# A change to a kernel

A Trainium2 kernel in Tile. Each change is traced through the code before it is run; then its result is given, and at the end why.

## The inputs

From the reference program:

~~~python
D_MODEL = 1024
BATCH = 1
SEQ = 512
DEPTH = 2
GRID_W = 64
CTX_LEN = 256
HEAD_DIM = 64
ATTN_W = D_MODEL // 2
N_Q_HEADS = ATTN_W // HEAD_DIM
N_KV_HEADS = max(1, N_Q_HEADS // 4)
GQA_GROUP = N_Q_HEADS // N_KV_HEADS
KV_W = N_KV_HEADS * HEAD_DIM
ROPE_AXIS_DIM = HEAD_DIM // 2
ROPE_THETA = 10000.0
Q_BLOCK = 128
FOURIER_W = D_MODEL // 4
FOURIER_GROUPS = 4
FOURIER_GROUP_DIM = FOURIER_W // FOURIER_GROUPS
HYENA_W = D_MODEL - ATTN_W - FOURIER_W
HYENA_BANDS = 16
HYENA_EMB = 1 + 2 * HYENA_BANDS
HYENA_FILTER_W = 64
HYENA_FAST_DECAY = 0.3
HYENA_SLOW_DECAY = 1.5
HYENA_TARGET = 1e-2
MIX_W = ATTN_W + FOURIER_W + HYENA_W
Q0 = 0
K0 = ATTN_W
V0 = K0 + KV_W
F0 = V0 + KV_W
H0 = F0 + FOURIER_W
IN_W = H0 + 3 * HYENA_W
D_FF = int(math.ceil(8 * D_MODEL / 3 / 128)) * 128
NORM_EPS = 1e-6
DEPTH_2 = 1
N_HEADS_DIL = D_MODEL // (2 * HEAD_DIM)
N_HEADS_NA = D_MODEL // (2 * HEAD_DIM)
WIDTH_DIL = N_HEADS_DIL * HEAD_DIM
WIDTH_NA = N_HEADS_NA * HEAD_DIM
NA_Q_ROWS = 4
def setup_inputs(seed=0):
    out = dict(first_inputs(seed))
    for name, value in second_inputs(seed + 1).items():
        if name != "x":
            out[name + "_2"] = value
    return out
def setup_inputs(seed=0):
    import zlib
    import numpy as np
    out = dict(_drawn_inputs(seed))
    spreads = {}
    factors = {'g_q': 8.0,
     'g_k': 8.0,
     'b_hy_conv': 7.871,
     'hy_b1': 2.955,
     'hy_fr1': 8.0,
     'hy_b2': 3.051,
     'hy_fr2': 8.0,
     'b_ffn_conv': 2.693,
     'g_out_dil_2': 3.976,
     'g_out_na_2': 4.962,
     'norm_ffn_g_2': 3.495,
     'b_group_2': 8.0,
     'b_router_2': 8.0,
     'norm_final_g_2': 2.915}
    for name, (base, spread) in spreads.items():
        noise = np.random.default_rng([zlib.crc32(name.encode()), seed]).standard_normal(out[name].shape)
        drawn = base * np.exp(spread * noise) if base else spread * noise
        out[name] = jnp.asarray(drawn.astype(out[name].dtype))
    for name, factor in factors.items():
        out[name] = (out[name] * factor).astype(out[name].dtype)
    return out
~~~

## The kernel

This version passes the check below. Parts that the changes do not touch are left out, as marked.

~~~python
import math
from collections import deque
from contextlib import contextmanager
import numpy as np
import concourse.bass as bass
import concourse.tile as tile
from concourse import mybir
F32 = mybir.dt.float32
F32R = mybir.dt.float32r
I32 = mybir.dt.int32
BF16 = mybir.dt.bfloat16
AF = mybir.ActivationFunctionType
# ... lines 13 to 33 left out
def consts():
# ... lines 35 to 87 left out
    rp = np.stack([cos, sin], 0).astype(f).reshape(2, 4, 128, 64)
# ... lines 89 to 114 left out
    def add(s, name, a):
        a = np.asarray(a)
        if a.shape[0] < 128:
            a = np.concatenate([a, np.zeros((128 - a.shape[0],) + a.shape[1:], a.dtype)], 0)
        s.off[name] = (s.n, a.shape[1])
        s.parts.append(a)
        s.n += a.shape[1]
# ... lines 122 to 126 left out
    I = {k: np.asarray(v) for k, v in I.items()}
# ... lines 128 to 201 left out
class FM:
    def __init__(s, K, nb, c=True, name="f"):
# ... lines 204 to 217 left out
    def part(s, p, kb, g):
        return s.xb(p, kb) if g == "x" else s.cb(p, kb)
# ... lines 220 to 225 left out
class Kern:
    def __init__(K, tc, A, off, out, dbg=None):
        K.tc, K.nc, K.A, K.off, K.out = tc, tc.nc, A, off, out
        K.dbg = dbg or {}
        K.n = 0
        K.bal = 0.0
        K.gate = None
        K.marks = []
    def pg(K, shape, dt, name):
        return K.pp.tile(shape, dt, tag="pg", name=name)
    def bank(K, shape, dt=F32, name="ps", tag="b"):
        return K.ps.tile(shape, dt, tag=tag, name=name, bufs=K.PS[tag])
    @contextmanager
    def psum(K, **tags):
        with K.tc.tile_pool(name="ps", bufs=1, space=PSUM, reuse_waits="tile") as K.ps:
            K.PS = tags
            yield
    def sm(K, shape, name, dt=F32, bufs=4):
        return K.sp.tile(shape, dt, tag=name, name=name, bufs=bufs)
    def t2(K, shape, name, dt=F32):
        return K.sq.tile(shape, dt, tag="t2", name=name, bufs=K.B_t2)
    def te(K, shape, name, dt=F32):
        return K.sq.tile(shape, dt, tag="te", name=name, bufs=K.B_te)
    def v(K, name, a=0, b=None):
# ... lines 250 to 260 left out
        K.lastmm = mm(out, st[1], mv[0], start=False, stop=stop)
    def wload(K, src, pg=None, off=None, pool=False):
        nc = K.nc
        raw = K.wp.tile([128, 1024], F32, tag="raw", name="raw", bufs=K.NRAW)
# ... lines 265 to 274 left out
        (nc.gpsimd if pool else nc.vector).tensor_tensor(lo, raw, hi.bitcast(F32), op=ALU.subtract)
# ... lines 276 to 279 left out
    def split(K, hi, lo, src, eng=None):
        nc = K.nc
        nc.scalar.activation(hi, src, AF.Copy)
        (eng or nc.vector).tensor_tensor(lo, src, hi.bitcast(F32), op=ALU.subtract)
    def rsqrt(K, v, n, mul, add, name="rs", bufs=4):
        nc = K.nc
        s = K.sm([128, n], name + "s", bufs=bufs)
        nc.vector.tensor_scalar(s, v, mul, add, op0=ALU.mult, op1=ALU.add)
# ... lines 288 to 290 left out
    def setup(K):
        nc, A = K.nc, K.A
        nv = A["cv"].shape[1]
        K.cv = K.cp.tile([128, nv], F32, name="cv")
        nc.sync.dma_start(K.cv, A["cv"])
        K.ident = K.cp.tile([128, 128], F32, name="ident")
        nc.sync.dma_start(K.ident, A["ident"])
        K.identr = K.cp.tile([128, 128], F32R, name="identr")
        nc.vector.tensor_copy(K.identr, K.ident)
        K.nf = 0
        K.sgn = K.cp.tile([128, 19], F32, name="sgn")
        nc.sync.dma_start(K.sgn, A["sgn"])
        K.alt = K.cp.tile([128, 4, 4], F32R, name="alt")
        nc.vector.tensor_copy(K.alt.rearrange("p a b -> p (a b)"), K.sgn[:, 0:16])
        K.hyrn = [[None, None], [None, None]]
        K.hyk = [[None, None], [None, None]]
        K.hyq = [[None, None], [None, None]]
        K.cs = K.cp.tile([128, 8, 32], F32, name="cs")
# ... lines 309 to 311 left out
        K.mhalf = K.cp.tile([128, 16], F32, name="mhalf")
        nc.vector.memset(K.mhalf, -0.5)
        K.md = [[K.dp.tile([2, 1024], F32, name=f"md{i}{g}") if g in (2, 5) else None for g in range(6)] for i in range(2)]
        K.mc = [[None if g in (2, 5) else K.cp.tile([128, 8, 2], F32, name=f"mc{i}{g}") for g in range(6)] for i in range(2)]
        K.xd = K.dp.tile([768, 1024], F32, name="xd")
    def setup3(K):
        K.rope = K.cp.tile([128, 2, 4, 64], F32, name="rope")
# ... lines 319 to 323 left out
    def mod(K, i, groups, ahead=False, tag="m"):
# ... lines 325 to 362 left out
        K.nc.scalar.activation(junk, src, AF.Square, accum_out=ss)
    def to_h(K, xs, tb0, h, cols, dst=None):
# ... lines 365 to 369 left out
        xn = []
# ... lines 371 to 376 left out
        A, B = cols
# ... lines 378 to 400 left out
    def gated(K, ins, gate=None):
# ... lines 402 to 406 left out
    def ldr(K, shape, name, src, pg=None):
# ... lines 408 to 412 left out
    def tt(K, out, a, b, op):
        K.bal += K.share
        if K.bal >= 1.0:
            K.bal -= 1.0
            K.nc.gpsimd.tensor_tensor(out, a, b, op=op)
        else:
            K.nc.vector.tensor_tensor(out, a, b, op=op)
    def butterfly(K, X, sg, names, pg=None):
        A, B = X
        pg = pg or K.pg
        Va = pg([128, 2, 2, 256], F32, names + "a")
        Vb = pg([128, 2, 2, 256], F32, names + "b")
        add, sub = ALU.add, ALU.subtract
# ... lines 426 to 433 left out
    def sums(K, P, names, pg=None):
# ... lines 435 to 446 left out
        nc.vector.tensor_scalar(a, ps, b, fr, op0=ALU.add, op1=ALU.mult)
# ... lines 448 to 457 left out
    def whi(K, shape, dt, name):
        return K.wp.tile(shape, dt, tag="whi", name=name, bufs=K.NW)
    def wlo(K, shape, dt, name):
        return K.wp.tile(shape, dt, tag="wlo", name=name, bufs=K.NW)
# ... lines 462 to 502 left out
    def filter(K, i, g, h2, w3, dec, hf):
# ... lines 504 to 541 left out
        ae = K.te([128, 512], "altr")[:nb]
        nc.scalar.activation(ae, alt, AF.Copy)
        fin = K.bank([128, 24], name="fin")
# ... lines 545 to 554 left out
        K.hyrn[i][g] = rn
# ... lines 556 to 559 left out
        K.hyq[i][g] = e
# ... lines 561 to 567 left out
        if nb == 4:
            V = K.butterfly(K.sums(Fs, "ksum", K.whi), 1, "kv", K.whi)
        else:
# ... lines 571 to 573 left out
            V = [t]
        kd = K.dp.tile([len(V), 128, 1024], F32, name=f"hyk{i}{g}")
        K.hyk[i][g] = kd
# ... lines 577 to 581 left out
        nc.scalar.activation(dst, ps, AF.Identity, scale=w[1], bias=w[3])
        nc.vector.scalar_tensor_tensor(dst[:, 1:n], ps[:, 0:n - 1], w[0], dst[:, 1:n], op0=ALU.mult, op1=ALU.add)
        nc.vector.scalar_tensor_tensor(dst[:, 0:n - 1], ps[:, 1:n], w[2], dst[:, 0:n - 1], op0=ALU.mult, op1=ALU.add)
    def fm_prod(K, h, w, g, tag="b"):
        n = 512 if g == "x" else 256
        ps = K.bank([128, n], name="fps", tag=tag)
# ... lines 588 to 590 left out
    def mixer_in(K, i, pair, h, last):
# ... lines 592 to 626 left out
        for tb in range(6):
# ... lines 628 to 632 left out
            nc.scalar.activation(kr[tb // 4][:, tb % 4].rearrange("p h d -> p (h d)"), ps[:, 0:128], AF.Copy)
            V = q.V[0][:, tb] if tb < 4 else q.V[1][:, tb - 4]
            pv = ps[:, 128:256].rearrange("p (h d) -> p h d", d=64)
            if last:
                nc.scalar.activation(V, pv, AF.Copy)
            else:
              nc.scalar.activation(V[:, :, 0], pv, AF.Copy)
              nc.vector.tensor_tensor(V[:, :, 1], pv, V[:, :, 0].bitcast(F32), op=ALU.subtract)
# ... lines 641 to 644 left out
        K.fd = K.dp.tile([6, 128, 1024], F32, name=f"fd{i}")
        for b in range(2):
            w = K.wk(K.wload(A["win"][i, 6 + b]), 128)
            for g in gs:
# ... lines 649 to 651 left out
                K.split(hi, lo, ps)
                for p, t in enumerate((hi, lo)):
# ... lines 654 to 676 left out
        K.gate = K.lastmm
        return q
    def rot(K, z, x, tv, shape):
# ... lines 680 to 682 left out
        T, H = shape
        for hf in range(2):
            for a in range(2):
                if T == 1:
                    K.nc.gpsimd.tensor_tensor(zv[:, 0, :, a, hf], xv[:, 0, :, a, 1 - hf],
                                              tv[:, :, a, hf].to_broadcast([128, H, 16]), op=ALU.mult)
                else:
                    K.nc.gpsimd.tensor_tensor(zv[:, :, :, a, hf], xv[:, :, :, a, 1 - hf],
                                              tv[:, :, a, hf].unsqueeze(2).to_broadcast([128, T, H, 16]), op=ALU.mult)
    def q_steps(K, i, q, ps, tb, T1, T2):
# ... lines 693 to 698 left out
        def s1():
            nc.scalar.activation(x2.rearrange("p a b -> p (a b)"), ps, AF.Copy)
            nc.scalar.activation(y2.rearrange("p a b -> p (a b)"), ps, AF.Square)
            nc.vector.tensor_reduce(ss, y2, axis=AX.X, op=ALU.add)
            st["r"] = K.rsqrt(ss, 8, 1.0, 64 * EPS, "qr", bufs=2)
        def s2():
            if tb < 4:
                z = K.t2([128, 1, 8, 64], "qz")
                K.rot(z, x, T2[:, 0, tb:tb + 1], (1, 8))
                nc.vector.tensor_tensor(y2, x2, T1[:, 0, tb].unsqueeze(1).to_broadcast([128, 8, 64]), op=ALU.mult)
                nc.vector.tensor_tensor(y2, y2, z[:, 0], op=ALU.add)
            else:
                nc.vector.tensor_tensor(y2, x2, K.v(f"gq{i}").unsqueeze(1).to_broadcast([128, 8, 64]), op=ALU.mult)
            nc.vector.tensor_tensor(y2, y2, st["r"].unsqueeze(2).to_broadcast([128, 8, 64]), op=ALU.mult)
        def s3():
            c0 = (tb % 4) * 128
            for hq in range(2):
                t = K.t2([128, 4, 2, 64], "qt", F32R)
                yv = y2[:, 4 * hq:4 * hq + 4]
                nc.scalar.activation(t[:, :, 0], yv, AF.Copy)
                nc.vector.tensor_tensor(t[:, :, 1], yv, t[:, :, 0].bitcast(F32), op=ALU.subtract)
# ... lines 720 to 722 left out
                if tb < 4:
                    for b in range(2):
                        K.ev(q.Qx[2 * hq + b][:, :, c0:c0 + 128], pt[:, 2 * b:2 * b + 2].bitcast(F32))
                else:
                    K.ev(q.Qc[hq][:, :, c0:c0 + 128], pt.bitcast(F32))
        return [s1, s2, s3]
    def k_steps(K, i, q, x, c, T1, T2):
        nc = K.nc
        T = 2 if c else 4
# ... lines 732 to 735 left out
        def s1():
            nc.scalar.activation(y, x, AF.Square)
            nc.vector.tensor_reduce(ss, y, axis=AX.X, op=ALU.add)
            st["r"] = K.rsqrt(ss.rearrange("p t h -> p (t h)"), 2 * T, 1.0 / 64, EPS, "kr", bufs=2).rearrange("p (t h) -> p t h", h=2)
        def s2():
            if not c:
                z = K.t2([128, 4, 2, 64], "kz")
                K.rot(z, x, T2[:, 1], (4, 2))
                nc.vector.tensor_tensor(y, x, T1[:, 1].unsqueeze(2).to_broadcast([128, 4, 2, 64]), op=ALU.mult)
                nc.vector.tensor_tensor(y, y, z, op=ALU.add)
            else:
                g = K.v(f"gk{i}")
                nc.vector.tensor_tensor(y.rearrange("p t h d -> p (t h) d"), x.rearrange("p t h d -> p (t h) d"),
                                        g.unsqueeze(1).to_broadcast([128, 2 * T, 64]), op=ALU.mult)
            nc.vector.tensor_tensor(y, y, st["r"].unsqueeze(3).to_broadcast([128, T, 2, 64]), op=ALU.mult)
        def s3(tb):
            t = K.t2([128, 2, 2, 2, 64], "kt", F32R)
            yv = y[:, tb].unsqueeze(2).to_broadcast([128, 2, 2, 64])
            nc.scalar.activation(t[:, 0], yv, AF.Copy)
            nc.vector.tensor_tensor(t[:, 1], yv, t[:, 0].bitcast(F32), op=ALU.subtract)
# ... lines 756 to 759 left out
            for a in range(2):
                dst = ((q.KHc, q.KLc) if c else (q.KHx, q.KLx))[a]
                K.ev(dst[:, :, tb * 128:tb * 128 + 128], pt[:, 2 * a:2 * a + 2].bitcast(F32))
# ... lines 763 to 782 left out
    def ev(K, dst, src):
        K.n += 1
        if K.n % 2:
            K.nc.scalar.activation(dst, src, AF.Copy)
        else:
            K.nc.vector.tensor_copy(dst, src)
    def attn_unit(K, q, main, extra, vmain, vextra, dst, f32=False):
# ... lines 790 to 793 left out
        for j in range(2):
            n, kh, kl, bias, _ = main[j]
            s = K.bank([128, 512], name="sps", tag="S")[:, :n]
# ... lines 797 to 799 left out
            if bias is None:
                nc.vector.tensor_reduce(mx[:, 0, j:j + 1], s, axis=AX.X, op=ALU.max, negate=True)
            else:
                nc.vector.tensor_tensor_reduce(out=e, in0=s, in1=bias, scale=-1.0, scalar=1e38, op0=ALU.add, op1=ALU.min,
                                               accum_out=mx[:, 0, j:j + 1])
                s = e
            E.append(e)
            sp.append(s)
        nm = mx[:, 0]
        if extra:
            sx = K.bank([128, 2, 256], name="sxps", tag="S")
            ex = K.te([128, 2, 256], "Ex")
# ... lines 812 to 814 left out
            nc.vector.tensor_reduce(mx[:, 1], sx, axis=AX.X, op=ALU.max, negate=True)
            nm = K.sm([128, 2], "nm")
            nc.vector.tensor_tensor(nm, mx[:, 0], mx[:, 1], op=ALU.min)
        sm = K.sm([128, 2, 2], "smx")
        for j in range(2):
            nc.scalar.activation(E[j], sp[j], AF.Exp, bias=nm[:, j:j + 1], scale=1.0 if main[j][3] is None else -1.0,
                                 accum_out=sm[:, 0, j:j + 1])
        if extra:
            for j in range(2):
                nc.scalar.activation(ex[:, j], sx[:, j], AF.Exp, bias=nm[:, j:j + 1], accum_out=sm[:, 1, j:j + 1])
            nc.vector.tensor_tensor(sm[:, 0], sm[:, 0], sm[:, 1], op=ALU.add)
        rr = K.sm([128, 2], "rr")
        nc.vector.reciprocal(rr, sm[:, 0])
        nb = len(vmain)
# ... lines 829 to 835 stand in the diff
                for t, e, n in ((p[:, 0:4], E[j], 4), (p[:, 4:6], ex[:, j], 2)):
                    pt = K.bank([128, 4, 128], name="ptp", tag="T")[:, :n]
                    for b in range(n):
                        nc.tensor.transpose(pt[:, b], e[:, b * 128:b * 128 + 128], K.ident)
                    K.ev(t, pt)
                for b in range(6):
                    K.mark = nc.tensor.matmul(po[64 * j:64 * j + 64], vmain[b] if b < 4 else vextra[b - 4], p[:, b], start=b == 0, stop=b == 5, tile_position=(0, 64 * j))
            dst(po, None)
            return
        hi = K.pg([128, 4, 256], F32R, "pth")
        lo = K.pg([128, 4, 256], F32R, "ptl")
        for j in range(2):
# ... lines 848 to 850 left out
            nc.gpsimd.tensor_tensor(E[j], E[j], rr[:, j:j + 1].to_broadcast([128, n]), op=ALU.mult)
            pt = K.bank([128, 4, 128], name="ptp", tag="T")
            for b in range(nj):
                nc.tensor.transpose(pt[:, b], E[j][:, b * 128:b * 128 + 128], K.ident)
            c = slice(j * 128, j * 128 + 128)
            K.split(hi[:, o:o + nj, c], lo[:, o:o + nj, c], pt[:, :nj])
        if extra:
            for j in range(2):
                nc.gpsimd.tensor_tensor(ex[:, j], ex[:, j], rr[:, j:j + 1].to_broadcast([128, 256]), op=ALU.mult)
            pt = K.bank([128, 2, 2, 128], name="ptx", tag="T")
            for j in range(2):
                for b in range(2):
                    nc.tensor.transpose(pt[:, b, j], ex[:, j, b * 128:b * 128 + 128], K.ident)
            xl = K.pg([128, 2, 2, 256], F32R, "ptx")
            v = pt.rearrange("p b j c -> p b (j c)")
            K.split(xl[:, 0], xl[:, 1], v)
        po = K.bank([128, 256], name="po", tag="o")
        mm = []
        for b in range(nb):
            js = [j for j in range(2) if main[j][4] <= b < main[j][4] + main[j][0] // 128]
            c = slice(js[0] * 128, js[-1] * 128 + 128)
            for t in (hi, lo):
                mm.append((po[:, c], vmain[b], t[:, b, c], len(js)))
        if extra:
            for b in range(2):
                for p in range(2):
                    mm.append((po, vextra[b], xl[:, p, b], 2))
        mm.sort(key=lambda t: -t[3])
        for j, (o, v, t, _) in enumerate(mm):
            K.mark = nc.tensor.matmul(o, v, t, start=(j == 0), stop=(j == len(mm) - 1))
        t = K.t2([64, 256], "pvl")
        nc.scalar.activation(t, po[64:128], AF.Copy)
# ... lines 883 to 890 left out
    def attention(K, i, q, mixA, last):
        nc = K.nc
        V = [[[t[:, b, kvh] if last else t[:, b, kvh].rearrange("p a b -> p (a b)") for b in range(n)] for t, n in zip(q.V, (4, 2))]
             for kvh in range(2)]
        def out(hi, lo):
            def dst(a, b):
                if b is None:
                    K.split(hi, lo, a)
                    return
                f = K.t2([128, 128], "pvf")
                for hh in range(2):
                    c = slice(hh * 128, hh * 128 + 128)
                    nc.vector.tensor_tensor(f[64 * hh:64 * hh + 64], a[:, c], b[:, c], op=ALU.add)
                K.split(hi, lo, f)
            return dst
        for qb in range(4 if last else 6):
            for hp in range(4):
# ... lines 908 to 910 left out
                c = slice(qb % 4 * 128, qb % 4 * 128 + 128)
# ... lines 912 to 918 left out
    def fourier(K, i, out, last, pg, t2):
# ... lines 920 to 923 left out
        wf = t2([128, 2, 256], "wf")
        nc.sync.dma_start(wf.rearrange("p a b -> p (a b)"), A["wfour"][i])
        wr = pg([128, 2, 2, 256], F32R, "wr")
        K.split(wr[:, 0], wr[:, 1], wf)
        tf = [[K.ldr([128, 2, 384], f"tf{p}{j}", A["ftab"][2 * p + j], pg) for j in range(2)] for p in range(2)]
        W = pg([128, 2, 512], F32R, "Wh"), pg([128, 2, 512], F32R, "Wl")
        for b in range(2):
# ... lines 931 to 934 left out
            K.split(W[0][:, b], W[1][:, b], ps)
        yield
        for g in (["x"] if last else ["x", "c"]):
            nb = 4 if g == "x" else 2
            ab = []
            for r in range(nb):
                if r % 2 == 0:
                    tl = [pg([128, 2, 512], F32R, f"ab{z}") for z in range(2)]
                ps = K.bank([128, 512], name="abps")
                for b in range(2):
                    st = tuple((Fx[z][:, b] if g == "x" else Fc[:, z, b])[:, r:r + nb * 127 + 1:nb] for z in range(2))
                    K.mm3(ps, st, (W[0][:, b], W[1][:, b]), b == 0, b == 1)
                K.split(tl[0][:, r % 2], tl[1][:, r % 2], ps)
                ab.append((tl[0][:, r % 2], tl[1][:, r % 2]))
                if r % 2:
                    yield
            for ob in range(2):
# ... lines 952 to 964 left out
                y = t2([128, 512], "foy")
                if g == "x":
                    e = t2([128, 2, 256], "foe")
                    nc.scalar.activation(e[:, 0, 0:128], P[2][:, 0:128], AF.Copy)
                    nc.scalar.activation(e[:, 1], P[3], AF.Copy)
                    ac = t2([128, 2, 256], "foac")
                    nc.vector.tensor_tensor(ac[:, 0, 0:128], P[0][:, 0:128], e[:, 0, 0:128], op=ALU.add)
                    nc.vector.tensor_tensor(ac[:, 0, 128:256], P[0][:, 0:128], e[:, 0, 0:128], op=ALU.subtract)
                    nc.vector.tensor_tensor(ac[:, 1, 0:128], P[1][:, 0:128], e[:, 1, 0:128], op=ALU.add)
                    nc.vector.tensor_tensor(ac[:, 1, 128:256], P[1][:, 128:256], e[:, 1, 128:256], op=ALU.subtract)
                    nc.gpsimd.tensor_tensor(y[:, 0:256], ac[:, 0], ac[:, 1], op=ALU.add)
                    nc.vector.tensor_tensor(y[:, 256:512], ac[:, 0], ac[:, 1], op=ALU.subtract)
                else:
                    m = 2.0 ** 0.5
                    y = y[:, 0:256]
                    e = t2([128, 128], "foe")
                    nc.scalar.activation(e, P[0][:, 0:128], AF.Copy, scale=m)
                    nc.vector.scalar_tensor_tensor(y[:, 0:128], P[1][:, 0:128], m, e, op0=ALU.mult, op1=ALU.add)
                    nc.vector.scalar_tensor_tensor(y[:, 128:256], P[1][:, 0:128], -m, e, op0=ALU.mult, op1=ALU.add)
                K.split(out.part(0, ob, g), out.part(1, ob, g), y)
                yield
    def hyena(K, i, out, last, pg, t2):
# ... lines 987 to 989 left out
        for gi, g in enumerate(["x"] if last else ["x", "c"]):
# ... lines 991 to 1002 left out
            for j in range(nb // 2):
                t = pg([128, 2, 2, 256], F32, f"kt{j}")
                K.gated(nc.sync.dma_start(t.rearrange("p a b c -> p (a b c)"), K.hyk[i][gi][j]))
                kt.append(t)
            ut = [pg([128, 4, 256], F32R, f"ut{z}") for z in range(2)]
            for r in range(nb):
                ps = K.bank([128, 256], name="utp")
                for cb in range(2):
                    nc.tensor.transpose(ps[:, cb * 128:cb * 128 + 128], u[:, cb, r:r + nb * 127 + 1:nb], K.ident)
                K.split(ut[0][:, r], ut[1][:, r], ps)
# ... lines 1013 to 1015 left out
            for j in range(nb // 2):
                t = pg([128, 2, 2, 256], F32, f"us{j}")
                e = t2([128, 2, 256], "hue")
                for r in (j, j + nb // 2):
# ... lines 1020 to 1023 left out
                    if r == j:
                        nc.scalar.activation(e, ps, AF.Copy)
                nc.vector.tensor_tensor(t[:, 0], e, ps, op=ALU.add)
                nc.vector.tensor_tensor(t[:, 1], e, ps, op=ALU.subtract)
                Sm.append(t)
                yield
            V = K.butterfly(Sm, 1, "uv", pg) if nb == 4 else Sm
            yield
            for v, k in zip(V, kt):
                m = pg([128, 2, 2, 256], F32, "um")
                for j in range(2):
                    K.tt(m[:, j], v[:, j], k[:, j, 1].unsqueeze(1).to_broadcast([128, 2, 256]), ALU.mult)
                    K.tt(v[:, j], v[:, j], k[:, j, 0].unsqueeze(1).to_broadcast([128, 2, 256]), ALU.mult)
                    K.tt(v[:, j, 0], v[:, j, 0], m[:, j, 1], ALU.subtract)
                    K.tt(v[:, j, 1], v[:, j, 1], m[:, j, 0], ALU.add)
                    yield
            if nb == 4:
                Z = [V[0][:, 0], V[0][:, 1], V[1][:, 0], V[1][:, 1]]
# ... lines 1042 to 1094 left out
    def down(K, y, tbs, items, first, tag="b"):
        nc = K.nc
        n = len(items)
        for tb in tbs:
# ... lines 1099 to 1113 left out
        xs = {}
        for tb in tbs:
# ... lines 1116 to 1118 left out
    def pair(K, i, w, p, y, xs, h, G, cols, last=False):
        nc = K.nc
        tb = (2 * p, 2 * p + 1)
# ... lines 1122 to 1135 left out
        K.to_h([xs[t] for t in tb], tb[0], h, cols, ys)
# ... lines 1137 to 1186 left out
        K.gate = K.lastmm
# ... lines 1188 to 1195 left out
        K.share = 0.5 if last else 0.3
# ... lines 1197 to 1201 left out
            return tc.tile_pool(name="wp", bufs=1)
# ... lines 1203 to 1240 left out
                                K.ya = K.wp.tile([128, 1024], F32, tag="raw", name="ya", bufs=K.NRAW)
# ... lines 1242 to 1267 left out
                    return fx.tile(shape, dt, tag="ft", name=name, bufs=4)
# ... lines 1269 to 1306 left out
        K.xs = K.xload(tbs, i == 0)
        K.G = K.grows(i, 0, i == 1)
        K.down(y, tbs, [((lambda tb, b=b: (mixF if b < 2 else mixH).st(b % 2, tb)), ws[b]) for b in range(4)], False)
    def second(K, h):
        nc, A = K.nc, K.A
        y, xs, G = K.y, K.xs, K.G
        K.mf = [K.pg([128, 2, 512], F32, f"mf{b}") for b in range(4)]
        K.acc = [K.t2([128, 512], f"acc{b}") for b in range(2)]
        mix = FM(K, 8, False, "mix2")
        with K.psum(S=3, T=2, o=1, b=2):
            K.phase("win2")
            wv = [K.wk(K.wload(A["win2"][8 + j], K.px), 512) for j in range(4)]
            V = []
            for p in range(2):
                K.pair(1, 1, p, y, xs, h, G, (K.v("gm2"), None), True)
                for kb in (2 * p, 2 * p + 1):
# ... lines 1323 to 1325 left out
                    V.append(K.vsplit(ps))
# ... lines 1327 to 1332 left out
            for n in range(8):
# ... lines 1334 to 1340 left out
                if n == 7:
                    K.w2raw = []
                    for k in range(4):
                        t = K.pg([128, 1024], F32, "w2raw")
                        nc.sync.dma_start(t, A["wout2"][4 + k])
                        K.w2raw.append(t)
# ... lines 1347 to 1361 left out
                if n == 3:
                    V = []
                    for kb in range(4):
                        ps = K.bank([128, 512], name="vps")
                        for j in range(4):
                            nc.tensor.transpose(ps[:, j * 128:j * 128 + 128], vf[j][:, kb * 128:kb * 128 + 128], K.ident)
                        V.append(K.vsplit(ps))
# ... lines 1369 to 1371 left out
        ps = K.bank([128, 4], name="oss")
        for tb in range(4):
            K.nc.tensor.matmul(ps[:, tb:tb + 1], K.acc[br][:, tb * 128:tb * 128 + 128], K.sgn[:, 16:17], start=True, stop=True)
        return K.rsqrt(ps, 4, 1.0 / 512, EPS, "or")
    def out2(K, x, mix, k0, tb, ws, r):
        n = len(ws)
        for hf in range(2):
            c = slice(hf * 512, hf * 512 + 512)
# ... lines 1380 to 1383 left out
    def vsplit(K, ps):
        t = K.pg([128, 8, 2, 64], F32R, "v2")
        pv = ps.rearrange("p (h d) -> p h d", d=64)
        K.split(t[:, :, 0], t[:, :, 1], pv)
# ... lines 1388 to 1394 left out
    def vna(K, j, h, vf):
        w = K.wk(K.wload(K.A["win2"][20 + j]), 128)
        ps = K.fm_prod(h, w, "x")
# ... lines 1398 to 1400 left out
        K.nc.scalar.activation(K.loc(t), K.perm(ps), AF.Copy)
        vf.append(t)
    def mix_split(K, mix, b):
# ... lines 1404 to 1406 left out
        K.nc.scalar.activation(hi, f, AF.Copy, scale=gain)
        K.nc.vector.scalar_tensor_tensor(lo, f, gain, hi.bitcast(F32), op0=ALU.mult, op1=ALU.subtract)
    def head_steps(K, n, h, T):
        nc, A = K.nc, K.A
        br, hp = divmod(n, 4)
        T[n] = [None] * 4
        def qk(s):
# ... lines 1414 to 1416 left out
            lo = K.px([128, 2, 512], F32R, "s2l") if s else K.t2([128, 512], "qlo", F32R)
            for hh in range(2):
                r, o = slice(64 * hh, 64 * hh + 64), slice(64 - 64 * hh, 128 - 64 * hh)
# ... lines 1420 to 1423 left out
                nc.scalar.activation(hv, src, AF.Copy, scale=sc)
                nc.vector.scalar_tensor_tensor(lv, src, sc, hv.bitcast(F32), op0=ALU.mult, op1=ALU.subtract)
# ... lines 1426 to 1433 left out
        def bias():
            bt = []
            for hh in range(2):
                b = K.pg([128, 896], F32, "b2")
                if br == 0:
                    sl = 2.0 ** (-8.0 * (2 * hp + hh + 1) / 8.0)
                    nc.vector.scalar_tensor_tensor(b, K.dt[0], sl, K.dt[1], op0=ALU.mult, op1=ALU.add)
                else:
                    K.gated(nc.sync.dma_start(b, A["rpb"][2 * hp + hh]))
                bt.append(b)
            T[n][3] = bt
        return [lambda: qk(0), lambda: qk(1), bias]
    def heads(K, n, T, V, side):
# ... lines 1447 to 1451 left out
        for qp in range(2):
# ... lines 1453 to 1456 left out
            for hh in range(2):
                main = []
                k0 = 0
                for j in range(2):
# ... lines 1461 to 1466 left out
                    main.append((m, KH[:, hh, kb * 128:kb * 128 + m], KL[:, hh, kb * 128:kb * 128 + m], bt[hh][:, o:o + m], kb - k0))
                nb = 4 if br == 0 else 3
                vst = [V[k0 + b][:, 2 * hp + hh].rearrange("p a b -> p (a b)") for b in range(nb)]
                def dst(a, b, hh=hh):
                    r = slice(64 * hh, 64 * hh + 64)
# ... lines 1472 to 1478 left out
            else:
                sq = K.t2([128, 256], "pvs")
                nc.gpsimd.tensor_tensor(locv(sq), f, f, op=ALU.mult)
                nc.gpsimd.tensor_tensor(tokv(acc), tokv(acc), locv(sq), op=ALU.add)
    def second_tail(K, mix, xs):
        nc, A = K.nc, K.A
        mo = K.pg([128, 512], F32, "moec")
        nc.sync.dma_start(mo, A["moec"])
        wr = K.pg([128, 8, 20], F32, "wrt")
        nc.sync.dma_start(wr.rearrange("p k n -> p (k n)"), A["wrt"])
        nc.gpsimd.tensor_tensor(wr, wr, K.v("gf2").unsqueeze(2).to_broadcast([128, 8, 20]), op=ALU.mult)
        K.eqm = K.rp.tile([128, 256], BF16, name="eqm")
        nc.scalar.activation(K.eqm, mo[:, 128:384], AF.Copy)
        lg = K.rp.tile([128, 4, 20], F32, name="rlg")
# ... lines 1493 to 1499 stand in the diff
        ro = K.branch_norm(1)
        K.wstream(5)
        for tb in range(4):
            K.out2(xs[tb], mix, 4, tb, ws, ro[:, tb:tb + 1])
# ... lines 1504 to 1523 stand in the diff
            if tb < 3:
                nc.gpsimd.tensor_tensor(xs[tb], xs[tb], G, op=ALU.mult)
                nc.scalar.activation(xs[tb], xs[tb], AF.Copy, scale=r)
            else:
                nc.vector.scalar_tensor_tensor(xs[tb], xs[tb], r, G, op0=ALU.mult, op1=ALU.mult)
            nc.sync.dma_start(K.out[tb * 128:tb * 128 + 128, :], xs[tb])
    def route_in(K, x, tb, gf, xnd, wr, lt, lg):
        nc = K.nc
        xt = K.pg([128, 8, 128], F32, "xt")
        for h in range(2):
            ps = K.bank([128, 4, 128], name="rxt", tag="T")
            for k in range(4):
                nc.tensor.transpose(ps[:, k], x[:, (4 * h + k) * 128:(4 * h + k) * 128 + 128], K.ident)
            K.ev(xt[:, 4 * h:4 * h + 4], ps)
        for k in range(8):
            nc.tensor.matmul(lt[:, tb], xt[:, k], wr[:, k], start=(k == 0), stop=(k == 7))
        ss = K.sm([128, 1], "mss")
        K.sumsq(x, ss)
        r = K.rsqrt(ss, 1, 1.0 / D, EPS, "mr")
        nc.vector.scalar_tensor_tensor(lg[:, tb], lt[:, tb], r, K.v("bgr"), op0=ALU.mult, op1=ALU.add)
# ... lines 1544 to 1550 stand in the diff
        red = nc.vector.tensor_reduce
        def sm(shape, name, dt=F32):
            return K.rp.tile([128] + shape, dt, name=name)
        io, e16, r15, tok, dsc, wc = mo[:, 0:128], mo[:, 384:400], mo[:, 400:416], mo[:, 416:420], mo[:, 420:424], mo[:, 424:466]
        dv = dsc.unsqueeze(1).to_broadcast([128, 4, 4])
        def first_max(v, name):
            m, o, t = sm([4], name + "m"), sm([4, 4], name + "o"), sm([4], name + "t")
            red(m, v, axis=AX.X, op=ALU.max)
            tt(o, v, m.unsqueeze(2).to_broadcast([128, 4, 4]), op=ALU.is_equal)
            tt(o, o, dv, op=ALU.mult)
            red(t, o, axis=AX.X, op=ALU.max)
            tt(o, o, t.unsqueeze(2).to_broadcast([128, 4, 4]), op=ALU.is_equal)
            return m, o
        gm, go = first_max(lg[:, :, 0:4], "rg")
        ge, gw = sm([4, 4], "rge"), sm([4], "rgw")
        tt(ge, lg[:, :, 0:4], gm.unsqueeze(2).to_broadcast([128, 4, 4]), op=ALU.subtract)
        nc.scalar.activation(ge, ge, AF.Exp)
        tmp = sm([4, 4, 4], "rtmp")
        tt(tmp, lg[:, :, 4:20].rearrange("p t (g e) -> p t e g", g=4), go.unsqueeze(2).to_broadcast([128, 4, 4, 4]), op=ALU.mult)
        el = sm([4, 4], "rel")
        red(el, tmp, axis=AX.X, op=ALU.add)
        m1, o1 = first_max(el, "ra")
        e2 = sm([4, 4], "re2")
        stt(e2, o1, -1e30, el, op0=ALU.mult, op1=ALU.add)
        m2, o2 = first_max(e2, "rb")
        OH = sm([2, 4, 4, 4], "roh")
        for c, o in enumerate((o1, o2)):
            tt(OH[:, c], o.unsqueeze(2).to_broadcast([128, 4, 4, 4]), go.unsqueeze(3).to_broadcast([128, 4, 4, 4]), op=ALU.mult)
        OH = OH.rearrange("p c t g e -> p c (t g e)")
        M = sm([64], "rM", BF16)
        tt(M, OH[:, 0], OH[:, 1], op=ALU.add)
# ... lines 1582 to 1592 left out
        ts(ov, n, 128.0, None, op0=ALU.is_gt)
        stt(ov, n, 256.0, ov, op0=ALU.is_gt, op1=ALU.add)
        stt(ov, n, 384.0, ov, op0=ALU.is_gt, op1=ALU.add)
        a = o
        for j, d in enumerate((1, 2, 4, 8)):
            b = sm([32], f"rp{j}")
            nc.vector.memset(b[:, 0:16], 0.0)
            tt(b[:, 16:32], a[:, 16:32], a[:, 16 - d:32 - d], op=ALU.add)
# ... lines 1601 to 1603 left out
        nov = sm([1], "rnov", I32)
        nc.vector.tensor_copy(nov, inc[:, 15:16])
        g, hi = sm([64], "rg1"), sm([64], "rhi")
        ts(g, rk, 128.0, None, op0=ALU.is_ge)
        stt(hi, rk, 256.0, g, op0=ALU.is_ge, op1=ALU.add)
        stt(hi, rk, 384.0, hi, op0=ALU.is_ge, op1=ALU.add)
        d = sm([16], "rd")
        tt(d, pre, r15, op=ALU.add)
        g4 = g.rearrange("p (t e) -> p t e", e=16)
        tt(g4, g4, d.unsqueeze(1).to_broadcast([128, 4, 16]), op=ALU.mult)
        tt(g4, g4, e16.unsqueeze(1).to_broadcast([128, 4, 16]), op=ALU.add)
        X = sm([2, 64], "rX")
        tt(X[:, 0], g, hi, op=ALU.add)
        stt(X[:, 1], hi, -128.0, rk, op0=ALU.mult, op1=ALU.add)
        P = sm([2, 2, 64], "rP")
        for c in range(2):
            tt(P[:, c], X, OH[:, c].unsqueeze(1).to_broadcast([128, 2, 64]), op=ALU.mult)
        S = sm([2, 2, 4], "rS")
        red(S, P.rearrange("p c x (t e) -> p c x t e", e=16), axis=AX.X, op=ALU.add)
# ... lines 1623 to 1630 stand in the diff
        pi = K.bank([128, 24], name="ridx", tag="r2")
        for j in range(8):
            nc.tensor.matmul(pi, B[:, j], At[:, j // 4, j % 4], start=(j == 0), stop=(j == 7))
        idx = sm([24], "ridx", I32)
        nc.vector.tensor_copy(idx, pi)
        j7 = io[:, 0:7].unsqueeze(2).to_broadcast([128, 7, 16])
        u, w = sm([7, 16], "ru"), sm([7, 16], "rw7")
        tt(u, j7, pre.unsqueeze(1).to_broadcast([128, 7, 16]), op=ALU.is_ge)
        tt(w, j7, inc.unsqueeze(1).to_broadcast([128, 7, 16]), op=ALU.is_lt)
        tt(u, u, w, op=ALU.mult)
        tt(u, u, e16.unsqueeze(1).to_broadcast([128, 7, 16]), op=ALU.mult)
        ex = sm([7], "rex")
        red(ex, u, axis=AX.X, op=ALU.add)
        wrow = sm([7, 6], "rwr", I32)
        stt(wrow, ex.unsqueeze(2).to_broadcast([128, 7, 6]), 768.0, wc.rearrange("p (j c) -> p j c", c=6), op0=ALU.mult, op1=ALU.add)
        red(gw, ge, axis=AX.X, op=ALU.add)
        nc.vector.reciprocal(gw, gw)
        W = sm([2, 4], "rw")
        dd, s = sm([4], "rdd"), sm([4], "rs1")
        tt(dd, m2, m1, op=ALU.subtract)
        nc.scalar.activation(dd, dd, AF.Exp)
        ts(s, dd, 1.0, None, op0=ALU.add)
# ... lines 1653 to 1661 stand in the diff
        if K.nraw % 2 == 0 or j >= 19:
            raw = K.wp.tile([128, 1024], F32, tag="raw", name="raw", bufs=K.NRAW)
        else:
            raw = K.pg([128, 1024], F32, "rawp")
        if j < 16:
            nc.sync.dma_start(raw, A["wexp"][(6 * j + c) * 128:(6 * j + c + 1) * 128, :])
        else:
            nc.gpsimd.indirect_dma_start(out=raw, out_offset=None, in_=A["wexp"],
                                         in_offset=bass.IndirectOffsetOnAxis(ap=K.wrow[:, j - 16, c:c + 1], axis=0))
        return raw
    def wstream(K, depth):
        while len(K.wq) < depth and K.wn < 19 * 6:
            j, c = K.order[K.wn // 6], K.wn % 6
            K.wq.append((c, j, K.wraw(j, c)))
            K.wn += 1
    def wconv(K, raw, pool, pg=False):
# ... lines 1678 to 1680 left out
        else:
            hi = K.wp.tile([128, 1024], F32R, tag="whi", name="whi", bufs=K.NW)
            lo = K.wp.tile([128, 1024], F32R, tag="wlo", name="wlo", bufs=K.NW)
        nc.scalar.activation(hi, raw, AF.Copy)
        (nc.gpsimd if pool else nc.vector).tensor_tensor(lo, raw, hi.bitcast(F32), op=ALU.subtract)
        return hi, lo
    def wnext(K, j, cs):
        out = []
        for c in cs:
            c_, j_, raw = K.wq.popleft()
            assert (c_, j_) == (c, j)
# ... lines 1692 to 1698 stand in the diff
                return [K.wconv(K.wraw(j, c), False) for c in cs]
        def load(j):
            x = K.pg([128, 1024], F32, "xg")
            nc.gpsimd.indirect_dma_start(out=x, out_offset=None, in_=xnd,
                                         in_offset=bass.IndirectOffsetOnAxis(ap=idx[:, j:j + 1], axis=0))
            return x
        def rows(x):
            t = [K.pg([128, 8, 128], F32R, f"xgt{p}") for p in range(2)]
            for h in range(2):
                ps = K.bank([128, 4, 128], name="xgp", tag="T")
                for k in range(4):
# ... lines 1710 to 1722 stand in the diff
            for k in range(2):
                nc.tensor.transpose(pt[:, k], a[:, k * 128:k * 128 + 128], K.ident)
            s = K.t2([128, 2, 2, 128], "mas", F32R)
# ... lines 1726 to 1739 stand in the diff
        prev = None
        for i, j in enumerate(tiles):
# ... lines 1742 to 1753 stand in the diff
    def build(K):
        tc = K.tc
        K.NRAW, K.NW, K.NRM, K.B_t2, K.B_te = 4, 4, 2, 8, 6
        NP = 26
        with tc.tile_pool(name="cp", bufs=1) as K.cp, tc.tile_pool(name="sp", bufs=1) as K.sp, \
             tc.tile_pool(name="pp", bufs=NP) as K.pp, tc.tile_pool(name="dp", bufs=1, space=DRAM) as K.dp:
            K.setup()
            with tc.tile_pool(name="sq", bufs=1) as K.sq:
                with tc.tile_pool(name="rm", bufs=1) as K.rm:
                    K.layer(0)
                K.layer(1)
                with tc.tile_pool(name="wp2", bufs=1) as K.wp:
                    K.NRAW, K.NW, K.NPX = 2, 2, 8
                    mix, xs = K.second(FM(K, 8, False, "h"))
            with tc.tile_pool(name="wp3", bufs=1) as K.wp, tc.tile_pool(name="sq2", bufs=1) as K.sq, tc.tile_pool(name="rp", bufs=1) as K.rp, K.psum(b=2, T=2, g=2, r=1, r2=1):
                K.NRAW, K.NW, K.B_t2 = 9, 4, 4
                K.nraw, K.wn, K.wq, K.wrow, K.WDEPTH = 0, 0, deque(), None, 18
                K.order = list(range(10)) + [16, 17, 18] + list(range(10, 16))
# ... lines 1772 to 1786 left out
~~~

## The check

Each version is built for the chip and then run in the instruction-level simulator with its race detector on. The run must end, and the outputs must be finite and agree with the reference within bounds. A version can fail by a data race, a semaphore race, a deadlock, NaN or inf, wrong values, a read of memory that it has not written, or a refusal by the build. The simulator fills memory that was never written with NaN and refuses most reads of bytes that still belong to an earlier tile. Tile gives a tile its slot at its first write; tiles of one tag take their slots in the order in which the code first writes them, while other ready work may be reordered; a deadlock over slots is found when the kernel is built.

## Change 1, to the kernel above

~~~diff
--- before.py
+++ after.py
@@ -829,7 +829,7 @@
         if f32:
             for j in range(2):
                 nc.gpsimd.tensor_tensor(E[j], E[j], rr[:, j:j + 1].to_broadcast([128, 512]), op=ALU.mult)
-                nc.gpsimd.tensor_tensor(ex[:, j], ex[:, j], rr[:, j:j + 1].to_broadcast([128, 256]), op=ALU.mult)
+                nc.scalar.activation(ex[:, j], ex[:, j], AF.Copy, scale=rr[:, j:j + 1])
             po = K.bank([128, 128], name="po", tag="o")
             for j in range(2):
                 p = K.pg([128, 6, 128], F32, "ptf")
@@ -1493,7 +1493,10 @@
         G = K.row(A["grow"][1:2], "gfin")
         gf = K.row(A["grow"][0:1], "gf2")
         xnd = K.dp.tile([512, 1024], F32, name="xnd")
-        K.yb = K.dp.tile([23 * 128, 1024], F32, name="yb")
+        K.yb = K.dp.tile([23 * 128 + 1, 1024], F32, name="yb")
+        z = K.pg([1, 1024], F32, "zrow")
+        nc.gpsimd.memset(z, 0.0)
+        nc.scalar.dma_start(K.yb[23 * 128:23 * 128 + 1, :], z)
         lt = K.bank([128, 4, 20], name="rtp", tag="r")
         K.phase("wout2")
         ws = [K.wconv(t, False) for t in K.w2raw]
@@ -1504,20 +1507,69 @@
             K.route_in(xs[tb], tb, gf, xnd, wr, lt, lg)
         K.phase('route')
         K.wstream(K.WDEPTH)
-        W, idx, wrow, pos, nov = K.route(lg, mo)
+        idx, wrow, pos, tl, sl, wsl, nov = K.route(lg, mo)
         K.phase('moe')
         K.wrow = wrow
-        K.moe(K.order, xnd, idx, wrow, K.wnext)
+        fin = K.order[-2:]
+        S = K.pg([128, 2, 4, 128], F32R, "fS")
+        T = {}
+        def scatter_from():
+            io = mo[:, 0:128]
+            for z, j in enumerate(fin):
+                m, u = K.rp.tile([128, 2, 4], F32, name=f"fm{z}"), K.rp.tile([128, 4], F32, name=f"fu{z}")
+                nc.vector.tensor_scalar(m, tl, float(j), None, op0=ALU.is_equal)
+                t = K.rp.tile([128, 2, 4], F32, name=f"ft{z}")
+                nc.vector.scalar_tensor_tensor(t, sl, 1.0, m, op0=ALU.add, op1=ALU.mult)
+                nc.vector.tensor_tensor(u, t[:, 0], t[:, 1], op=ALU.add)
+                nc.vector.tensor_scalar(u, u, 1.0, None, op0=ALU.subtract)
+                o = K.pg([128, 4, 128], F32, "fo")
+                nc.vector.tensor_tensor(o, io.unsqueeze(1).to_broadcast([128, 4, 128]), u.unsqueeze(2).to_broadcast([128, 4, 128]),
+                                        op=ALU.is_equal)
+                ps = K.bank([128, 4, 128], name="fsp", tag="T")
+                for b in range(4):
+                    nc.tensor.transpose(ps[:, b], o[:, b], K.ident)
+                K.ev(S[:, z], ps)
+        def gather(p, ahead):
+            def add(t, tb):
+                (nc.gpsimd if ahead and tb == 3 else nc.vector).tensor_tensor(xs[tb], xs[tb], t, op=ALU.add)
+            ts = []
+            for tb in range(4):
+                for c in range(2):
+                    t = K.pg([128, 1024], F32, "yg")
+                    nc.gpsimd.indirect_dma_start(out=t, out_offset=None, in_=K.yb,
+                                                 in_offset=bass.IndirectOffsetOnAxis(ap=p[:, c, tb:tb + 1], axis=0))
+                    if ahead:
+                        ts.append((t, tb))
+                    else:
+                        add(t, tb)
+            for t in ts:
+                add(*t)
+        def part(ps, tb, h, z):
+            for p in range(2):
+                nc.tensor.matmul(ps, S[:, z, tb], T[z][p][:, h * 512:h * 512 + 512], start=(z == 0 and p == 0), stop=(z == 1 and p == 1))
+        def rest():
+            gather(pos[0], True)
+            for tb in range(2):
+                for h in range(2):
+                    K.early[tb, h] = K.bank([128, 512], name="fsc", tag="Tg"[h])
+                    part(K.early[tb, h], tb, h, 0)
+        K.early = {}
+        K.moe(K.order, xnd, idx, wsl, K.wnext, fin, T, scatter_from, rest)
+        for tb in range(4):
+            for h in range(2):
+                ps = K.early.get((tb, h))
+                if ps is None:
+                    ps = K.bank([128, 512], name="fsc")
+                    part(ps, tb, h, 0)
+                part(ps, tb, h, 1)
+                c = slice(h * 512, h * 512 + 512)
+                nc.vector.tensor_tensor(xs[tb][:, c], xs[tb][:, c], ps, op=ALU.add)
         rv = nc.values_load(nov[0:1, 0:1], min_val=0, max_val=7)
         with K.tc.If(rv > 3):
-            K.moe(range(19, 23), xnd, idx, wrow)
+            K.moe(range(19, 23), xnd, idx, wsl)
+            gather(pos[1], False)
         K.phase('final')
         for tb in range(4):
-            for c in range(2):
-                t = K.pg([128, 1024], F32, "yg")
-                nc.gpsimd.indirect_dma_start(out=t, out_offset=None, in_=K.yb,
-                                             in_offset=bass.IndirectOffsetOnAxis(ap=pos[:, c, tb:tb + 1], axis=0))
-                nc.vector.scalar_tensor_tensor(xs[tb], t, W[:, c, tb:tb + 1], xs[tb], op0=ALU.mult, op1=ALU.add)
             ss = K.sm([128, 1], "fss")
             K.sumsq(xs[tb], ss)
             r = K.rsqrt(ss, 1, 1.0 / D, EPS, "fr")
@@ -1544,7 +1596,6 @@
         xn = K.pg([128, 1024], F32, "xn")
         nc.vector.scalar_tensor_tensor(xn, x, r, gf, op0=ALU.mult, op1=ALU.mult)
         nc.sync.dma_start(xnd[tb * 128:tb * 128 + 128, :], xn)
-        nc.sync.dma_start(K.yb[(19 + tb) * 128:(20 + tb) * 128, :], xn)
     def route(K, lg, mo):
         nc = K.nc
         tt, ts, stt = nc.vector.tensor_tensor, nc.vector.tensor_scalar, nc.vector.scalar_tensor_tensor
@@ -1623,8 +1674,8 @@
         At = sm([2, 4, 24], "rA", F32R)
         B = K.pg([128, 8, 128], F32R, "rB")
         tl, sl = S[:, :, 0], S[:, :, 1]
-        for c in range(2):
-            a = sm([4, 24], f"rAe{c}")
+        ae = [sm([4, 24], f"rAe{c}") for c in range(2)]
+        for c, a in enumerate(ae):
             tt(a, io[:, 0:24].unsqueeze(1).to_broadcast([128, 4, 24]), tl[:, c].unsqueeze(2).to_broadcast([128, 4, 24]), op=ALU.is_equal)
             tt(At[:, c], a, tok.unsqueeze(2).to_broadcast([128, 4, 24]), op=ALU.mult)
             tt(B[:, 4 * c:4 * c + 4], io.unsqueeze(1).to_broadcast([128, 4, 128]), sl[:, c].unsqueeze(2).to_broadcast([128, 4, 128]), op=ALU.is_equal)
@@ -1653,9 +1704,28 @@
         nc.vector.reciprocal(s, s)
         tt(W[:, 0], s, gw, op=ALU.mult)
         tt(W[:, 1], W[:, 0], dd, op=ALU.mult)
-        pos = sm([2, 4], "rpos", I32)
-        stt(pos, tl, 128.0, sl, op0=ALU.mult, op1=ALU.add)
-        return W, idx, wrow, pos, nov
+        aw = K.t2([128, 2, 4, 24], "raw_")
+        for c in range(2):
+            tt(aw[:, c], ae[c], W[:, c].unsqueeze(2).to_broadcast([128, 4, 24]), op=ALU.mult)
+        ap = K.t2([128, 2, 2, 4, 24], "rap", F32R)
+        K.split(ap[:, 0], ap[:, 1], aw)
+        pw = K.bank([128, 24], name="rwsl", tag="r")
+        for j in range(16):
+            nc.tensor.matmul(pw, B[:, j % 8], ap[:, j // 8, j % 8 // 4, j % 4], start=(j == 0), stop=(j == 15))
+        wsl = sm([24], "rwsl")
+        nc.vector.tensor_copy(wsl, pw)
+        p, u, m = sm([2, 4], "rpp"), sm([2, 4], "rpu"), sm([2, 2, 4], "rpm")
+        Z = 23 * 128.0
+        stt(p, tl, 128.0, sl, op0=ALU.mult, op1=ALU.add)
+        ts(p, p, Z, None, op0=ALU.subtract)
+        ts(u, tl, 15.5, None, op0=ALU.is_gt)
+        stt(u, tl, 18.5, u, op0=ALU.is_lt, op1=ALU.mult)
+        stt(m[:, 0], tl, 13.5, u, op0=ALU.is_lt, op1=ALU.add)
+        ts(m[:, 1], tl, 18.5, None, op0=ALU.is_gt)
+        tt(m, m, p.unsqueeze(1).to_broadcast([128, 2, 2, 4]), op=ALU.mult)
+        pi2 = sm([2, 2, 4], "rpos", I32)
+        ts(pi2, m, Z, None, op0=ALU.add)
+        return idx, wrow, (pi2[:, 0], pi2[:, 1]), tl, sl, wsl, nov
     def wraw(K, j, c):
         nc, A = K.nc, K.A
         K.nraw += 1
@@ -1692,7 +1762,7 @@
             out.append(K.wconv(raw, j < 16 and c == (2 if j == K.order[-1] else 2 + 3 * (c > 3)), c > 3))
             K.wstream(K.WDEPTH)
         return out
-    def moe(K, tiles, xnd, idx, wrow, weights=None):
+    def moe(K, tiles, xnd, idx, wsl, weights=None, fin=(), T=None, mid=None, rest=None):
         nc, A = K.nc, K.A
         if not weights:
             def weights(j, cs):
@@ -1710,13 +1780,13 @@
                     nc.tensor.transpose(ps[:, k], x[:, (4 * h + k) * 128:(4 * h + k) * 128 + 128], K.ident)
                 K.split(t[0][:, 4 * h:4 * h + 4], t[1][:, 4 * h:4 * h + 4], ps)
             return t
-        def up(t, w):
+        def up(j, t, w):
             ps = K.bank([128, 512], name="gups", tag="g")
             for k in range(8):
                 K.mm3(ps, (t[0][:, k], t[1][:, k]), (w[k // 2][0][:, k % 2], w[k // 2][1][:, k % 2]), k == 0, k == 7)
             a = K.t2([128, 256], "ma")
             nc.scalar.activation(a, ps[:, 0:256], AF.Silu)
-            nc.vector.tensor_tensor(a, a, ps[:, 256:512], op=ALU.mult)
+            nc.vector.scalar_tensor_tensor(a, a, wsl[:, j:j + 1], ps[:, 256:512], op0=ALU.mult, op1=ALU.mult)
             return a
         def act(a):
             pt = K.bank([128, 2, 128], name="mat", tag="T")
@@ -1726,14 +1796,21 @@
             K.split(s[:, 0], s[:, 1], pt)
             return s
         def down(j, s, w):
-            y = K.pg([128, 1024], F32, "yt")
+            if j in fin:
+                T[fin.index(j)] = y = [K.pg([128, 1024], F32R, f"yf{p}") for p in range(2)]
+            else:
+                y = K.pg([128, 1024], F32, "yt")
             for h in range(2):
                 c = slice(h * 512, h * 512 + 512)
                 ps = K.bank([128, 512], name="mdps", tag="b")
                 for k in range(2):
                     K.mm3(ps, (s[:, 0, k], s[:, 1, k]), (w[k][0][:, c], w[k][1][:, c]), k == 0, k == 1)
-                K.ev(y[:, c], ps)
-            nc.scalar.dma_start(K.yb[j * 128:j * 128 + 128, :], y)
+                if j in fin:
+                    K.split(y[0][:, c], y[1][:, c], ps)
+                else:
+                    K.ev(y[:, c], ps)
+            if j not in fin:
+                nc.scalar.dma_start(K.yb[j * 128:j * 128 + 128, :], y)
         tiles = list(tiles)
         xs = deque(load(j) for j in tiles[:2])
         t = rows(xs.popleft())
@@ -1742,12 +1819,16 @@
             if i + 2 < len(tiles):
                 xs.append(load(tiles[i + 2]))
             w = [K.wk(v, 512) for v in weights(j, range(4))]
-            a = up(t, w)
+            a = up(j, t, w)
             if xs:
                 t = rows(xs.popleft())
             if prev:
                 down(*prev)
             prev = (j, act(a), weights(j, (4, 5)))
+            if mid and i == 4:
+                mid()
+        if rest:
+            rest()
         down(*prev)
     def px(K, shape, dt, name):
         return K.wp.tile(shape, dt, tag="px", name=name, bufs=K.NPX)
~~~

### Trace

**Step 1. Inventory.**
- `attn_unit`: the scaling of `ex[:, j]` by `rr` moves from GpSimd to a ScalarE Copy with a pointer scale.
- `second_tail`, top: `yb` grows to 2945 rows; `zrow` (tag `pg`) is zeroed and stored to row 2944.
- `second_tail`, body: `S` (`pg`, 4096 B), `scatter_from`, `gather`, `part`, `rest`; early banks on tags `T` and `g`, late ones on `b`; `If` gains a gather; the weighted final gather goes.
- `route_in`: the preset of `yb` rows 19*128 to 23*128 goes.
- `route`: `rAe0` and `rAe1` are kept, `aw` and `ap` (tag `t2`) are added, `pw` (tag `r`), `wsl`, and two index sets.
- `moe`: `wsl` enters `up`; tiles in `fin` stay in SBUF as `yf0`/`yf1`; `mid` and `rest` hooks.

**Step 2. The ScalarE scale.** `nc.scalar.activation(ex[:, j], ex[:, j], AF.Copy, scale=rr[:, j:j + 1])`: `rr` is `[128, 2]` in SBUF, so the operand is one value per partition. The Trainium skill (ScalarE: Activation LUTs) allows a `[128,1]` pointer scale. The write is in place, element for element, after `reciprocal(rr, ...)`, and Tile orders the transposes after it. Legal, same numbers.

**Step 3. The zero row.** Row 23*128 = 2944 is the last of 2945. `z` is `[1, 1024]`, memset on GpSimd in SBUF, then stored. `Z = 23 * 128.0` names the same row.

**Step 4. Index values.** `p = tl*128 + sl - 2944`. `u` is 1 for 15.5 < tl < 18.5; `m[:, 0]` is (tl < 13.5) + u. For tl = 0, m = 1 and the index is sl. For tl = 13 it is 1664 + sl; for tl = 14 or 15, m = 0 gives 2944; for tl = 17, 2176 + sl; for tl = 20, 2944. `m[:, 1]` is 1 only above 18.5. All values are integers below 2^24, exact in fp32. Each choice therefore lands in exactly one of pos[0], `fin` or pos[1].

**Step 5. Does a gather read unwritten rows, now that the preset is gone?** `K.order` is 0..9, 16, 17, 18, 10..15, and `fin` = [14, 15]. `down` stores every row of tiles 0..13 and 16..18, which is what pos[0] can address besides 2944. Rows of 14 and 15 are never written, and step 4 never names them. pos[1] names 19..22, stored inside the same `If` before its gather. If `rv` is at most 3, three overflow tiles suffice and no token has tl above 18. Although `in_=K.yb` covers unwritten rows, the transfer reads the indexed ones. The rows named are all written.

**Step 6. Gather order.** `rest()` comes before the last `down(*prev)`, that of j = 15. By then `down` has run for 13 (at i = 17) and 14 (at i = 18). `if j not in fin` keeps 14 and 15 out of `yb`, so nothing the gather needs is still to come in code order. The Trainium skill (DMA: Bandwidth & Descriptors) says a dependent DMA must wait for the first one's completion semaphore; Tile emits that wait because `yb` is a tile of `K.dp`.

**Step 7. The routing weight.** At j = 0, `B[:, 0]` meets `ap[:, 0, 0, 0]`; at j = 7, `B[:, 7]` meets `ap[:, 0, 1, 3]`; at j = 15, `B[:, 7]` meets `ap[:, 1, 1, 3]`. `B` is filled at 4*c + tb, so the indices agree. The 16 products form one group, start at 0 and stop at 15, giving hi plus lo of W by slot and tile. Empty slots get 0. In `up`, `(a * wsl[:, j]) * ps` has one PSUM tensor input and an SBUF scalar. Down is linear, so the old `W` factor is carried over. `W` is finished before `aw`; `ae` is two separately named tiles, so neither is overwritten. `pw` takes tag `r` after `lt` has been read by `route_in`.

**Step 8. The scatter matrix.** At z = 0, j = 14: `u` is sl for a token on tile 14, else -1. `o[token, b, slot]` is one-hot or empty. Transposing gives `[slot, b, token]`, copied to `S[:, 0]`. `part` uses `S[:, z, tb]` as stationary and `T[z][p]` as moving, 512 columns: the output is token rows. A token's two experts differ, so `t[:, 0] + t[:, 1]` never has two terms. The one-hot is exact, and hi plus lo keeps the value.

**Step 9. Hook timing.** `mid` runs at i = 4 and writes `S`; its first reader is in `rest`. `T[0]` is set in the last iteration by `down` of 14, before `rest`. `T[1]` is set by the final `down`, before `part(ps, tb, h, 1)`. No read precedes its write.

**Step 10. PSUM slots.** The pool declares b=2, T=2, g=2, r=1, r2=1: eight banks. `rest` takes `"Tg"[h]` for tb 0 and 1: two T, two g, all held. Could the last `down` wait on them? It uses only tag `b`; its `act` transposes were issued before `rest`. Then tb 0 and 1 finish and free their banks, and tb 2 and 3 use two `b` banks in turn. Each accumulation group has its own bank, so one group's `first_mm` cannot clear another's bits. The `If` reuses T and g only after the early banks were added into `xs`. No cycle.

**Step 11. `pg` slots, 26.** Peak in the loop: at most 9 `rawp` (half of depth 18), 2 `xg`, 2 `xgt`, perhaps 4 down-weight tiles, `G`, `mo`, `S`, and 4 `xs` if they live there: 24. At `mid`, one `xg` is queued, `fo` takes one: 24. In `rest`: no raw weights, 8 `yg`, 2 `yf`, 4 weights, `S`, `G`, 4 `xs`: 20, and 2 more `yf`: 22. The `yg` tiles are freed by adds that depend on no later `down`. The `wconv` and `xload` lines are left out, so some of this is an upper guess. `zrow` needs only its own store to be freed.

**Step 12. Space.** Additions to `rp` are some hundreds of bytes. `raw_` (768 B) and `rap` (1536 B) fit under `mas` (2048 B) in `t2`; `S`, `yf`, `fo` fit 4 KiB slots. The total cannot be formed from what is printed.

**Step 13. Engines.** GpSimd's new compute (`zrow`, the add for tb 3) touches SBUF only. ScalarE's and VectorE's PSUM reads go to SBUF. The `If` body's `weights` fallback remains, and its `fin=()` sends all four tiles to `yb`.

**Step 14. Weighing.** No certain fault remains. The riskiest new access is the pos[0] gather over a partly unwritten `yb`, closed by `stt(m[:, 0], tl, 13.5, u, op0=ALU.is_lt, op1=ALU.add)` and the zero row. The leftover risk is slot pressure on `pg`, or space, through unseen lines. The forecast is that the version would pass.

Verdict before the run: it passes the check (chance of passing: 77 in 100).

### Result

The version deadlocked.

~~~text
DeadlockException: Deadlock detected!
Tile xg_20773 (needed by I-20772, BassTileConditionalBlock from kernel.py::1568) is waiting for a slot of tag 'pg' of pool 'pp' (bufs=26); only 5 of that tag's slots are held (by gfin_18109, x2_17813, x2_17872, x2_17934, x2_17993), but this control-flow block can't start until as many are free as its body uses.
If the tiles on a line above must be live at the same time, raise bufs= for their tag or give some of them another tag.
  line 1864, in kernel: with tile.TileContext(nc, schedule_with_timeline_sim=True) as tc:
~~~

## Trying a fix

The message says that the block behind `with K.tc.If(rv > 3)` needs more free `pg` slots than the pool can offer: 26 less the 5 held by `gfin` and four `x2`, so 21. The body's `moe(range(19, 23), ...)` takes per tile one `xg`, two `xgt` and one `yt`, 16 in all. Its raw weights take tag `raw`, because `j >= 19`. The added `gather(pos[1], False)` takes eight `yg` of `pg`: 24. The block evidently reserves for all of them, although each is freed by its add. That gather call set the deadlock off. With `bufs` and the 5 held tiles left as they are, the repair has to bring the body's count to 21 or less. The gather in the block can use tag `raw`, whose tiles have the same 4 KiB shape and which the body already uses beyond its 9 slots; this adds no space and keeps the gather conditional. The gather in `rest` is outside the block and stays on `pg`.

~~~diff
--- before.py
+++ after.py
@@ -1536,5 +1536,8 @@
             for tb in range(4):
                 for c in range(2):
-                    t = K.pg([128, 1024], F32, "yg")
+                    if ahead:
+                        t = K.pg([128, 1024], F32, "yg")
+                    else:
+                        t = K.wp.tile([128, 1024], F32, tag="raw", name="yg", bufs=K.NRAW)
                     nc.gpsimd.indirect_dma_start(out=t, out_offset=None, in_=K.yb,
                                                  in_offset=bass.IndirectOffsetOnAxis(ap=p[:, c, tb:tb + 1], axis=0))
~~~

The body then needs 16 `pg` slots against 21 free. Tag `raw` already has 24 tiles in the body for 9 slots, the streamed weights are all consumed before it, and the eight `yg` come after the last raw weight, each freed by its add, so no cycle arises. Space is unchanged. What remains is that a fault behind the deadlock shows, above all the gathers over a `yb` whose tiles 14 and 15 are never written, or wrong values. Chance of passing: 84 in 100.

The patched version passed the check.

The run confirms that taking the eight in-block `yg` off `pg` clears the deadlock, and that no fault stood behind it in the check; the patched version was not run on a chip. It does not show how the block counts its demand. The patch cures the fault for the check. The gathers in the block now share the 9 `raw` slots with its weights. No other place needs mending.

## Why change 1 failed

A Tile `If` is scheduled as a discrete unit, and the message adds that the block cannot start until as many slots of a tag are free as its body uses. Tiles written before the block and read after it keep their slots throughout, so nothing inside can free them. In the kernel before the change the body made 16 `pg` tiles, and the eight final `yg` came after the `If`, where each could wait for a slot by itself.

On a chip. The build stops while the instructions are being ordered, so no program exists and nothing reaches a chip.

The trace in hindsight. Step 11 went wrong. It counted `pg` in the loop, at `mid` and in `rest`, but never for the `If` body. Its sentence "The `yg` tiles are freed by adds that depend on no later `down`" holds for `rest` and settles nothing for the block. Step 13 saw that the body's `weights` fallback remained but counted nothing, and step 10 checked only PSUM tags there.

The printed code gave the body's sum: four trips of `xg`, `xgt0`, `xgt1` and `yt`, then eight `yg`; that `G` and the four `xs` hold slots of the tag is named in the message. That reuse inside the body does not lower this demand is inferred from the message and the sum, not from a printed rule. The count seems to be capped at `bufs`: the same body makes 24 `raw` tiles for 9 slots in the kernel that passes, and 32 in the patched version.

Step 14's "No certain fault remains" falls with step 11. It did name slot pressure on `pg`, but laid it to unseen lines. The runs showed no second fault, and the pass agrees with steps 4, 5 and 6, on which the gathers over a partly unwritten `yb` rest.

To carry over. When tile allocations move into a Tile `If`, or more tiles come to live across one, add up, tag by tag, the tiles the body makes, capped at `bufs`, and compare with `bufs` less the tiles that hold slots when the block is to start; where the first is larger, the block may be unable to start, even if its tiles reuse slots inside the body.
